# A change to a kernel

A Trainium2 kernel in Tile. Each change is traced through the code before it is run; then its result is given, and at the end why.

## The inputs

From the reference program:

~~~python
D_MODEL = 1024
BATCH = 1
SEQ = 1024
DEPTH = 1
N_ATT_HEADS = 8
HEAD_DIM = 64
ATT_WIDTH = N_ATT_HEADS * HEAD_DIM
Q_BLOCK = 128
CONV_WIDTH = 512
CONV_K = 3
N_GROUPS = 4
EXPERTS_PER_GROUP = 4
N_EXPERTS = N_GROUPS * EXPERTS_PER_GROUP
TOP_K_IN_GROUP = 2
D_EXPERT = 256
PLE_DIM = 256
EPS = 1e-6
NEG_INF = -1e30
PROJ_SIZES = (ATT_WIDTH, ATT_WIDTH, ATT_WIDTH, N_ATT_HEADS,
              CONV_WIDTH, CONV_WIDTH, CONV_WIDTH, D_MODEL, D_MODEL)
PROJ_WIDTH = 3 * ATT_WIDTH + N_ATT_HEADS + 3 * CONV_WIDTH + 2 * D_MODEL
kernel_name = "hybrid_fox_shortconv_hmoe_block"
_drawn_inputs = setup_inputs
def setup_inputs(seed: int = 0) -> dict:
    key = jax.random.key(seed)
    ks = jax.random.split(key, 24)
    L, D = DEPTH, D_MODEL
    f32 = jnp.float32
    def nrm(k, shape, scale):
        return jax.random.normal(k, shape, f32) * scale
    def gain(k, shape):
        return 1.0 + 0.05 * jax.random.normal(k, shape, f32)
    return {
        "x": nrm(ks[0], (BATCH, SEQ, D), 1.0),
        "p": nrm(ks[1], (DEPTH, BATCH, SEQ, PLE_DIM), 1.0),
        "attn_norm_g": gain(ks[2], (L, D)),
        "w_in": nrm(ks[3], (L, D, PROJ_WIDTH), D ** -0.5),
        "b_f": 1.0 + 3.0 * jax.random.uniform(ks[4], (L, N_ATT_HEADS), f32),
        "q_norm_g": gain(ks[5], (L, HEAD_DIM)),
        "k_norm_g": gain(ks[6], (L, HEAD_DIM)),
        "conv_w": nrm(ks[7], (L, CONV_K, CONV_WIDTH), CONV_K ** -0.5),
        "w_out_att": nrm(ks[8], (L, ATT_WIDTH, D), ATT_WIDTH ** -0.5),
        "w_out_conv": nrm(ks[9], (L, CONV_WIDTH, D), CONV_WIDTH ** -0.5),
        "w_o": nrm(ks[10], (L, D, D), D ** -0.5),
        "ffn_norm_g": gain(ks[11], (L, D)),
        "w_rg": nrm(ks[12], (L, D, N_GROUPS), D ** -0.5),
        "b_rg": nrm(ks[13], (L, N_GROUPS), 0.01),
        "w_re": nrm(ks[14], (L, D, N_EXPERTS), D ** -0.5),
        "b_re": nrm(ks[15], (L, N_EXPERTS), 0.01),
        "w_gate": nrm(ks[16], (L, N_EXPERTS, D, D_EXPERT), D ** -0.5),
        "w_up": nrm(ks[17], (L, N_EXPERTS, D, D_EXPERT), D ** -0.5),
        "w_down": nrm(ks[18], (L, N_EXPERTS, D_EXPERT, D), D_EXPERT ** -0.5),
        "ple_norm_g": gain(ks[19], (L, D)),
        "w_pg": nrm(ks[20], (L, D, D), D ** -0.5),
        "w_ple": nrm(ks[21], (L, PLE_DIM, D), PLE_DIM ** -0.5),
    }
def setup_inputs(seed=0):
    import zlib
    import numpy as np
    out = dict(_drawn_inputs(seed))
    spreads = {}
    factors = {'q_norm_g': 4.421, 'k_norm_g': 4.69, 'b_rg': 7.815, 'b_re': 7.338, 'ple_norm_g': 6.962}
    for name, (base, spread) in spreads.items():
        noise = np.random.default_rng([zlib.crc32(name.encode()), seed]).standard_normal(out[name].shape)
        drawn = base * np.exp(spread * noise) if base else spread * noise
        out[name] = __import__('jax').numpy.asarray(drawn.astype(out[name].dtype))
    for name, factor in factors.items():
        out[name] = (out[name] * factor).astype(out[name].dtype)
    return out
~~~

## The kernel

This version passes the check below. Parts that the changes do not touch are left out, as marked.

~~~python
from contextlib import ExitStack
import concourse.bass as bass
import concourse.tile as tile
from concourse import mybir
from concourse.bass import ds
from concourse._compat import with_exitstack
F32 = mybir.dt.float32
F32R = mybir.dt.float32r
BF = mybir.dt.bfloat16
FP16 = mybir.dt.float16
I32 = mybir.dt.int32
AF = mybir.ActivationFunctionType
ALU = mybir.AluOpType
AX = mybir.AxisListType
PSUM = bass.MemoryType.PSUM
S = 1024
D = 1024
NT = 8
H = 8
DH = 64
PAIRS = 4
E = 16
C = 176
EPS = 1e-6
EARLY = [26, 27, 28, 29, 30, 31, 31, 31]
WARM = 60
LOOK = 300
GPOOL = [3, 4, 5, 6, 7]
XGB = 4
POB = 4
NEG = -1e30
@with_exitstack
def trunk_layer(ctx: ExitStack, tc: tile.TileContext, x, wq0, wq, wc, wgb, wga, wA, wB, wo, wr,
                we, wpg, wple, pT, vecs, gains, out, dbg=None):
    nc = tc.nc
    dbg = dbg or {}
    def dump(name, ap, dst=None):
        if name in dbg:
            nc.sync.dma_start(dbg[name] if dst is None else dst(dbg[name]), ap)
    def f(ap):
        return ap.bitcast(F32)
    def pool(stack, name, bufs=1, **kw):
        return stack.enter_context(tc.tile_pool(name=name, bufs=bufs, reuse_waits="tile", **kw))
    const = pool(ctx, "const")
    ps = pool(ctx, "ps", space=PSUM)
    yatt = tc.dram_tile([4, 128, S], F32, name="yatt")
    sga_d = tc.dram_tile([8, 128, S], F32, name="sga")
    cgb_d = tc.dram_tile([8, 128, S], F32, name="cgb")
    h2_d = tc.dram_tile([S, D], F32, name="h2d")
    mark_d = tc.dram_tile([1, 1], F32, name="mark")
    pl_d = tc.dram_tile([S, D], F32, name="pld")
    JB = C // 128
    Y_d = tc.dram_tile([E * C, D], F32, name="Yd")
    Yo_d = tc.dram_tile([(8 - JB) * E * 128, D], F32, name="Yod")
    brow = [tc.dram_tile([8, 256 * (s + 1)], F32, name=f"brow{s}") for s in range(4)]
    vt = const.tile([128, 48], F32, name="vt")
    nc.sync.dma_start(vt, vecs)
    gq = const.tile([128, 1], F32, name="gq")
    nc.vector.tensor_scalar(gq, vt[:, 0:1], DH ** -0.5, None, op0=ALU.mult)
    gk = vt[:, 1:2]
    identF = const.tile([128, 128], F32, name="identF")
    nc.gpsimd.memset(identF, 1.0)
    nc.gpsimd.affine_select(identF, identF, pattern=[[1, 128]], compare_op=ALU.is_equal, fill=0.0,
                            base=0, channel_multiplier=-1)
    identB = const.tile([128, 128], BF, name="identB")
# ... lines 66 to 68 left out
    maskB = const.tile([128, 128], BF, name="maskB")
# ... lines 70 to 72 left out
    mh = const.tile([128, 1], F32, name="mh")
    nc.vector.memset(mh, -0.5)
    def rsqrt(dst, src, n, parts, bias=EPS):
        nc.vector.tensor_scalar(dst, src, 1.0 / n, bias, op0=ALU.mult, op1=ALU.add)
        nc.gpsimd.tensor_tensor(dst, dst, mh.to_broadcast(parts), op=ALU.pow)
    def split(hi, lo, src, lo_eng=None):
        nc.scalar.activation(hi, src, AF.Copy)
        (lo_eng or nc.vector).tensor_tensor(lo, src, f(hi), op=ALU.subtract)
    def mm3(acc, whi, wlo, xhi, xlo, k, nk):
        nc.tensor.matmul(acc, lhsT=whi, rhs=xhi, start=k == 0, stop=False)
        nc.tensor.matmul(acc, lhsT=whi, rhs=xlo, start=False, stop=False)
        nc.tensor.matmul(acc, lhsT=wlo, rhs=xhi, start=False, stop=k == nk - 1)
    def bank(tag, bufs):
        return ps.tile([128, 512], F32, name=tag, tag=tag, bufs=bufs)
    def acc_bank():
        return bank("acc", 2)
    def tr_bank():
        return bank("tr", 2)
    def s_bank():
        return bank("s", 3)
    def o_bank():
        return bank("o", 1)
    def row_norm(work, xt, gb, ht, xg=None):
        junk = [s_bank(), s_bank()]
        ss = work.tile([128, 4], F32, name="rn_ss", bufs=2)
        for i in range(2):
            nc.scalar.activation(junk[i], xt[:, i * 512:(i + 1) * 512], AF.Square,
                                 accum_out=ss[:, i:i + 1])
        nc.vector.tensor_tensor(ss[:, 2:3], ss[:, 0:1], ss[:, 1:2], op=ALU.add)
        rsqrt(ss[:, 3:4], ss[:, 2:3], D, [128, 1])
        if gb is None:
            nc.scalar.activation(ht, xt if xg is None else xg, AF.Copy, scale=ss[:, 3:4])
        else:
            nc.vector.scalar_tensor_tensor(ht, xt, ss[:, 3:4], gb, op0=ALU.mult, op1=ALU.mult)
        return ss[:, 3:4]
    def transpose_split(src, hi, lo):
        for g in range(2):
            tr = tr_bank()
            for c in range(4):
                nc.tensor.transpose(tr[:, c * 128:(c + 1) * 128],
                                    src[:, (4 * g + c) * 128:(4 * g + c + 1) * 128], identF)
            t3 = tr.rearrange("p (c t) -> p c t", c=4)
            split(hi[:, 4 * g:4 * g + 4], lo[:, 4 * g:4 * g + 4], t3)
    hstack = ExitStack()
    hp = pool(hstack, "hT")
    hTh = hp.tile([128, 8, S], F32R, name="hTh")
    hTl = hp.tile([128, 8, S], F32R, name="hTl")
    astack = ExitStack()
    ap_ = pool(astack, "att", side="right")
    gA = ap_.tile([128, D], F32, name="base", bufs=3)
    ones8 = ap_.tile([8, 512], F32, name="ones8")
    nc.vector.memset(ones8, 1.0)
    cs = ap_.tile([8, S], F32, name="cs")
    def tokens_load(t):
        xt = ap_.tile([128, D], F32, name="P", bufs=5)
        nc.sync.dma_start(xt, x[t * 128:(t + 1) * 128, :])
        return xt
    def tokens_in(t, xt=None):
        if xt is None:
            xt = tokens_load(t)
        if t in GPOOL:
            nc.gpsimd.tensor_tensor(xg := ap_.tile([128, D], F32, name="base", bufs=3), xt, gA, op=ALU.mult)
            row_norm(ap_, xt, None, xg, xg)
            xt = xg
        else:
            row_norm(ap_, xt, gA, xt)
        dump("h", xt, lambda d: d[t * 128:(t + 1) * 128, :])
        transpose_split(xt, hTh[:, :, t * 128:(t + 1) * 128], hTl[:, :, t * 128:(t + 1) * 128])
    def wq_raw(p, k):
        raw = ap_.tile([128, 392], F32, name="wraw", bufs=3)
        if p == 0:
            nc.sync.dma_start(raw, wq0[:, k, :])
        else:
            nc.sync.dma_start(raw[:, :384], wq[p - 1, :, k, :])
        return raw
    def load_wq(p, raws=None):
        w = 392 if p == 0 else 384
        ws = []
        for k in range(8):
# ... lines 152 to 155 left out
            wh = ap_.tile([128, 392], F32R, name="wqh", bufs=9)
            wl = ap_.tile([128, 392], F32R, name="wql", bufs=9)
# ... lines 158 to 160 left out
    def project(p, t, w, ws, V, fz):
# ... lines 162 to 169 left out
        sq = ap_.tile([128, 256], F32, name="sq", bufs=2)
        nc.scalar.activation(sq, acc[:, :256], AF.Square)
        ss = ap_.tile([128, 8], F32, name="ss", bufs=2)
        nc.vector.tensor_reduce(ss[:, 0:4], sq.rearrange("p (h d) -> p h d", h=4), axis=AX.X, op=ALU.add)
        rsqrt(ss[:, 4:8], ss[:, 0:4], DH, [128, 4])
        qn = ap_.tile([128, 4, 2, DH], F32, name="qn", bufs=2)
        nc.vector.tensor_tensor(
            qn, acc[:, :256].rearrange("p (h d) -> p h d", h=4)[:, :, None, :].to_broadcast([128, 4, 2, DH]),
            ss[:, 4:8][:, :, None, None].to_broadcast([128, 4, 2, DH]), op=ALU.mult)
        vv = acc[:, 256:384].rearrange("p (h d) -> p h d", h=2)
        nc.scalar.activation(V[:, :, t, 0:DH], vv, AF.Copy)
        nc.vector.tensor_tensor(V[:, :, t, DH:], vv, f(V[:, :, t, 0:DH]), op=ALU.subtract)
        if p == 0:
            nc.scalar.activation(fz[:, t % 4, :], acc[:, 384:392], AF.Copy)
        return qn
    def finish(p, t, qn, Qh, Ql, K):
        i = t % 2
        tok = slice(t * 128, (t + 1) * 128)
        tr = tr_bank()
        for n in range(4):
            nc.tensor.transpose(tr[:, n * 128:(n + 1) * 128], qn[:, n].rearrange("p a d -> p (a d)"), identF)
        t4 = tr.rearrange("p (n t) -> p n t", n=4)
        q = slice(i * 128, (i + 1) * 128)
        nc.scalar.activation(Qh[:, :, q], t4[:, 0:2], AF.Copy, scale=gq)
        nc.vector.scalar_tensor_tensor(Ql[:, :, q], t4[:, 0:2], gq, f(Qh[:, :, q]),
                                       op0=ALU.mult, op1=ALU.subtract)
        nc.scalar.activation(K[:, :, tok], t4[:, 2:4], AF.Copy, scale=gk)
        nc.vector.scalar_tensor_tensor(K[64:128, :, tok], t4[64:128, 2:4], gk[64:128], f(K[64:128, :, tok]),
                                       op0=ALU.mult, op1=ALU.subtract)
    def forget(hf, fz):
        tmp = ap_.tile([128, 4, 512], F32, name="K", bufs=2)
        z, e, L, u = [tmp[:8, i] for i in range(4)]
        tr = tr_bank()
        for i in range(4):
            nc.tensor.transpose(tr[:8, i * 128:(i + 1) * 128], fz[:, i, :], identF)
        nc.vector.tensor_scalar(z, tr[:8], vt[:8, 34:35], None, op0=ALU.add)
        nc.vector.scalar_tensor_tensor(e, z, -1.0, z, op0=ALU.mult, op1=ALU.min)
        nc.scalar.activation(e, e, AF.Exp)
        nc.vector.tensor_scalar(u, e, 1.0, -1.0, op0=ALU.add, op1=ALU.add)
        nc.scalar.activation(L, e, AF.Ln, bias=1.0)
        nc.vector.tensor_tensor(e, e, u, op=ALU.subtract)
        nc.scalar.activation(u, L, AF.Exp, scale=-1.0)
        nc.vector.tensor_tensor(e, e, u, op=ALU.mult)
        nc.vector.tensor_tensor(L, L, e, op=ALU.add)
        nc.vector.scalar_tensor_tensor(L, z, 0.0, L, op0=ALU.min, op1=ALU.subtract)
        c0 = hf * 512
        nc.vector.tensor_tensor_scan(cs[:, c0:c0 + 512], ones8, L,
                                     0.0 if hf == 0 else cs[:, c0 - 1:c0], op0=ALU.mult, op1=ALU.add)
        rows = ap_.tile([128, 2, S], F32, name="V", bufs=2)
        for i, s in enumerate((2 * hf, 2 * hf + 1)):
            n = 256 * (s + 1)
            nc.gpsimd.tensor_scalar(rows[:8, i, :n], cs[:, :n], -1.0, cs[:, 256 * s:256 * s + 1],
                                    op0=ALU.mult, op1=ALU.add)
            nc.scalar.dma_start(brow[s], rows[:8, i, :n])
    def attend_s(p, s, hd, Qh, Ql, K):
        n = 256 * (s + 1)
        base = ap_.tile([128, S], F32, name="base", bufs=3)
        nc.sync.dma_start(base[:, :n], brow[s][2 * p + hd:2 * p + hd + 1, :].to_broadcast([128, n]))
        P = []
        for i in range(2):
            qt = 2 * s + i
            nk = (qt + 1) * 128
            pt = ap_.tile([128, S], F32, name="P", bufs=5)
            st = ap_.tile([128, 8], F32, name="st", bufs=4)
            q = slice(i * 128, (i + 1) * 128)
            nch = 0
            for c0 in range(0, n, 512):
                cw = min(512, n - c0)
                valid = min(cw, nk - c0)
                sb = s_bank()
                diag = c0 <= qt * 128 < c0 + cw
# ... lines 241 to 259 left out
    def attend_v(p, s, hd, P, V):
        ob = o_bank()
        for g in range(s + 1):
# ... lines 263 to 270 left out
            ph = ap_.tile([128, 2, 256], F32R, name="ph", bufs=3)
            pl = ap_.tile([128, 2, 256], F32R, name="pl", bufs=3)
# ... lines 273 to 284 left out
        yl = ap_.tile([128, 256], F32, name="yl", bufs=1)
        y = ap_.tile([64, 256], F32, name="yo", bufs=2)
# ... lines 287 to 293 left out
    LEAD = 7
    def block_in(m):
        p, t = blocks[m]
        if t == 0:
            W8[p] = load_wq(p, raw0 if p == 0 else None)
            st8["K", p] = ap_.tile([128, 2, S], F32R, name="K", bufs=2)
            st8["V", p] = ap_.tile([128, 2, 8, 128], F32R, name="V", bufs=2)
        if t % 2 == 0:
            s = t // 2
            st8["Q", p, s] = (ap_.tile([128, 2, 256], F32R, name="Qh", bufs=4),
                              ap_.tile([128, 2, 256], F32R, name="Ql", bufs=4))
            if p == 0 and s % 2 == 0:
                st8["f", s // 2] = ap_.tile([128, 4, 8], F32, name="fz", bufs=2)
        st8["qn", m] = project(p, t, *W8[p], st8["V", p], st8.get(("f", t // 4)))
    def block_out(m):
        p, t = blocks[m]
        finish(p, t, st8.pop(("qn", m)), *st8["Q", p, t // 2], st8["K", p])
        if p == 0 and t % 4 == 3:
            forget(t // 4, st8["f", t // 4])
    def scores(n):
        p, s, hd = units[n]
        st8["P", n] = attend_s(p, s, hd, *st8["Q", p, s], st8["K", p])
    def values(n):
        p, s, hd = units[n]
        attend_v(p, s, hd, st8.pop(("P", n)), st8["V", p])
    def early_gate(j):
        ws = []
        for k0 in range(0, 8, 3):
            kn = min(3, 8 - k0)
            raw = ap_.tile([128, 392], F32, name="wraw", bufs=3)
            nc.sync.dma_start(raw[:, :kn * 128], wga[j][:, k0 * 128:(k0 + kn) * 128])
            wh = ap_.tile([128, 392], F32R, name="wqh", bufs=9)
            wl = ap_.tile([128, 392], F32R, name="wql", bufs=9)
            split(wh[:, :kn * 128], wl[:, :kn * 128], raw[:, :kn * 128], nc.gpsimd)
            ws += [(wh[:, i * 128:(i + 1) * 128], wl[:, i * 128:(i + 1) * 128]) for i in range(kn)]
        sg = ap_.tile([128, S], F32, name="K", bufs=2)
# ... lines 330 to 370 left out
    yh = yp.tile([128, 4, S], F32R, name="yh")
    yl_ = yp.tile([128, 4, S], F32R, name="yl")
    cstack = ExitStack()
    cp = pool(cstack, "conv", side="right")
    def wpiece(pl_, src, kn, bufs, rawbufs):
        raw = pl_.tile([128, 1024], F32, name="wraw", bufs=rawbufs)
        nc.sync.dma_start(raw, src)
        wh = pl_.tile([128, 1024], F32R, name="wh", bufs=bufs)
        wl = pl_.tile([128, 1024], F32R, name="wl", bufs=bufs)
        split(wh, wl, raw)
        return (wh.rearrange("p (k m) -> p k m", k=kn), wl.rearrange("p (k m) -> p k m", k=kn))
    def feat_mm(wp, h):
        acc = acc_bank()
        for k in range(8):
            mm3(acc, wp[0][:, k], wp[1][:, k], hTh[:, k, h * 512:(h + 1) * 512],
                hTl[:, k, h * 512:(h + 1) * 512], k, 8)
        return acc
    wC = wpiece(cp, wc[0, 0], 8, 4, 3)
    bmh = cp.tile([128, 4, S], F32R, name="bmh")
    bml = cp.tile([128, 4, S], F32R, name="bml")
    sgs = [cp.tile([128, S], F32, name="sg", bufs=2)]
    for j in range(4):
# ... lines 393 to 396 left out
        Ct = cp.tile([128, S], F32, name="Ct", bufs=1)
        cu = cp.tile([128, S + 2], F32, name="cu", bufs=2)
        tt = cp.tile([128, S], F32, name="tt", bufs=2)
# ... lines 400 to 418 left out
    for j in range(8):
# ... lines 420 to 422 left out
        sg = sgs.pop() if sgs else cp.tile([128, S], F32, name="sg", bufs=2)
# ... lines 424 to 433 left out
    for p in range(4):
        yr = cp.tile([128, 1024], F32, name="wraw", bufs=3)
# ... lines 436 to 441 left out
    mTh = mp.tile([128, 8, S], F32R, name="mTh")
    mTl = mp.tile([128, 8, S], F32R, name="mTl")
# ... lines 444 to 446 left out
    late = [ep.tile([128, S], F32, name=n) for n in ("ga1", "gb1")]
    late += [ep.tile([128, S], F32R, name=n) for n in ("wh1", "wl1")]
    def gates_in(j):
        g = [late[i] if j == 1 else ep.tile([128, S], F32, name=f"g{'ab'[i]}{j % 2}") for i in range(2)]
        for t, d in zip(g, (sga_d, cgb_d)):
            nc.sync.dma_start(t, d[j])
        nc.scalar.activation(g[0], g[0], AF.Sigmoid)
        return g
    def wA_in(i):
        raw = ep.tile([128, 1024], F32, name="wraw")
        nc.sync.dma_start(raw, wA[i])
        wh, wl = late[2:] if i == 1 else [ep.tile([128, 1024], F32R, name=f"w{c}{i % 2}") for c in "hl"]
        split(wh, wl, raw)
        return [w.rearrange("p (k m) -> p k m", k=4) for w in (wh, wl)]
    with tc.high_priority(offset=LOOK):
        wAp = wA_in(0)
        gates = gates_in(0)
    for j in range(8):
# ... lines 465 to 468 left out
        for h in range(2):
# ... lines 470 to 474 left out
            nc.gpsimd.tensor_tensor(ga[:, hs], ga[:, hs], gb[:, hs], op=ALU.add)
            split(mTh[:, j, hs], mTl[:, j, hs], ga[:, hs])
    estack.close()
    ystack.close()
    xp = pool(ctx, "x2", side="right")
    x2 = xp.tile([128, NT, D], F32, name="x2")
    lg = xp.tile([128, NT, 20], F32, name="lg")
    for t in range(NT):
        nc.sync.dma_start(x2[:, t], x[t * 128:(t + 1) * 128, :])
    plep = pool(ctx, "ple", side="right")
    wpl = plep.tile([128, 2, D], F32, name="wpl")
    gp = pool(ctx, "route", side="right")
    rstack = ExitStack()
    rt = pool(rstack, "rt", side="right")
    pstack = ExitStack()
    plp0 = pool(pstack, "ple0", side="right")
    pTs = [pl_.tile([128, 2, 512], F32, name=f"pT{h}") for h, pl_ in enumerate((plp0, plep))]
    fstack = ExitStack()
    fp = pool(fstack, "fw", side="right")
    wrt = fp.tile([128, 8, 20], F32, name="wrt")
    nc.sync.dma_start(wrt, wr)
    nc.vector.tensor_tensor(wrt, wrt, vt[:, 40:48, None].to_broadcast([128, 8, 20]), op=ALU.mult)
    wos = []
    for k in range(8):
        raw = wp_.tile([128, D], F32, name="woraw", bufs=1)
        nc.sync.dma_start(raw, wo[:, k, :])
        wh = wp_.tile([128, D], F32R, name="woh", bufs=8)
        wl = wp_.tile([128, D], F32R, name="wol", bufs=8)
        split(wh, wl, raw)
        wos.append((wh, wl))
    def out_proj(t, h):
        tok = slice(t * 128, (t + 1) * 128)
        hs = slice(h * 512, (h + 1) * 512)
        a = acc_bank()
        for k in range(8):
            wh, wl = wos[k]
            nc.tensor.matmul(a, lhsT=mTh[:, k, tok], rhs=wh[:, hs], start=k == 0, stop=False)
            nc.tensor.matmul(a, lhsT=mTl[:, k, tok], rhs=wh[:, hs], start=False, stop=False)
            nc.tensor.matmul(a, lhsT=mTh[:, k, tok], rhs=wl[:, hs], start=False, stop=k == 7)
        nc.vector.tensor_tensor(x2[:, t, hs], a, x2[:, t, hs], op=ALU.add)
    def norm2(t):
        h2 = fp.tile([128, D], F32, name="h2", bufs=2)
        rs = row_norm(fp, x2[:, t], None, h2)
        nc.scalar.dma_start(h2_d[t * 128:(t + 1) * 128, :], h2)
        return rs
    def x2_t(t, g):
        xT = fp.tile([128, 4, 128], F32, name="x2T", bufs=2)
        tr = tr_bank()
        for c in range(4):
            nc.tensor.transpose(tr[:, c * 128:(c + 1) * 128], x2[:, t, (4 * g + c) * 128:(4 * g + c + 1) * 128], identF)
        if g:
            nc.vector.tensor_copy(xT.rearrange("p c t -> p (c t)"), tr)
        else:
            nc.scalar.activation(xT.rearrange("p c t -> p (c t)"), tr, AF.Copy)
        return xT
    def router_mm(t, xT, rs):
        rb = o_bank()
        for k in range(8):
            nc.tensor.matmul(rb[:, :20], lhsT=xT[k // 4][:, k % 4], rhs=wrt[:, k], start=k == 0, stop=k == 7)
        nc.vector.scalar_tensor_tensor(lg[:, t], rb[:, :20], rs, vt[:, 14:34], op0=ALU.mult, op1=ALU.add)
    def gt(name, shape, dt=F32):
        return gp.tile([128] + shape, dt, name=name)
    def bc(ap, shape):
        return ap.to_broadcast([128] + shape)
    V_ = nc.vector
    desc = gt("desc", [4])
# ... lines 541 to 558 left out
    slot = gt("slot", [2, NT])
    loc = gt("loc", [2, NT])
    loci = gt("loci", [2, NT], I32)
    NM = 16 * -(-C // 128)
    toki = gt("toki", [NM], I32)
    seen = gt("seen", [E], BF)
    CUT = 6
# ... lines 566 to 571 left out
    def slot_table(tb, new, n, a, b, last):
        w = b - a
        for c in range(2):
            for t in range(w):
                A = new([128], FP16)
                B = new([n], FP16)
                V_.tensor_scalar(A, lane, jlo[:, c, a + t:a + t + 1], None, op0=ALU.is_equal)
                V_.tensor_scalar(B, lane[:, :n], slot[:, c, a + t:a + t + 1], tokid[:, a + t:a + t + 1],
                                 op0=ALU.is_equal, op1=ALU.mult)
                nc.tensor.matmul(tb[:, :n], lhsT=A, rhs=B, start=c == 0 and t == 0 and a == 0,
                                 stop=last and c == 1 and t == w - 1)
    def place(ts, hi):
        V_.scalar_tensor_tensor(jlo[:, :, ts], hi, -128.0, rank[:, :, ts], op0=ALU.mult, op1=ALU.add)
        V_.scalar_tensor_tensor(slot[:, :, ts], hi, float(E), eid[:, :, ts], op0=ALU.mult, op1=ALU.add)
    def route(a, b, tb):
        n = b - a
        ts = slice(a, b)
        def tmp(name, shape, dt=F32):
            return rt.tile([128] + shape, dt, name=f"{name}{a}")
        x = lg[:, ts].rearrange("p t (s e) -> p (t s) e", e=4)
        G = tmp("G", [5 * n, 4, 4], BF)
        Q = tmp("Q", [5 * n, 4, 4], BF)
        xj, xi = bc(x[:, :, None, :], [5 * n, 4, 4]), bc(x[:, :, :, None], [5 * n, 4, 4])
        V_.tensor_tensor(Q, xj, xi, op=ALU.is_equal)
        V_.tensor_tensor(G, xj, xi, op=ALU.is_gt)
        V_.tensor_tensor(Q, Q, bc(low[:, None], [5 * n, 4, 4]), op=ALU.mult)
        V_.tensor_tensor(G, G, Q, op=ALU.add)
        cr = tmp("cr", [5 * n * 4])
        V_.tensor_reduce(cr, G.rearrange("p s i j -> p (s i) j"), axis=AX.X, op=ALU.add)
        R = tmp("R", [2, n, 5, 4], BF)
        V_.tensor_tensor(R.rearrange("p c t s e -> p c (t s e)"), bc(cr[:, None], [2, 20 * n]),
                         bc(both[:, :, None], [2, 20 * n]), op=ALU.is_equal)
        OH = tmp("OH", [2, n, 4, 4], BF)
# ... lines 605 to 633 left out
        slot_table(tb, lambda sh, dt: rt.tile([128] + sh, dt, name=f"oh{sh[0]}", bufs=4), NM,
# ... lines 635 to 664 left out
    for t in range(NT):
        out_proj(t, 0)
        if t:
            xT = [x2_t(t - 1, g) for g in range(2)]
        out_proj(t, 1)
        if t:
            router_mm(t - 1, xT, rs)
        rs = norm2(t)
        if t == 4:
            nc.sync.dma_start(wpl, wple)
            for h in range(2):
                nc.sync.dma_start(pTs[h], pT[:, :, h * 512:(h + 1) * 512])
        if t == CUT:
            gates1 = route(0, CUT, tb)
    with tc.high_priority():
        router_mm(NT - 1, [x2_t(NT - 1, g) for g in range(2)], rs)
        route2 = route(CUT, NT, tb)
        V_.tensor_copy(toki, tb[:, :NM])
    gates1()
    route2()
    dump("x2", x2, lambda d: d.rearrange("(t p) d -> p t d", p=128))
    dump("lg", lg)
    fstack.close()
    mstack.close()
    wq_ = pool(ctx, "wring")
    def wring(src):
        raw = wq_.tile([128, 1024], F32, name="wraw", bufs=2)
        nc.sync.dma_start(raw, src)
        wh = wq_.tile([128, 1024], F32R, name="wh", bufs=10)
        wl = wq_.tile([128, 1024], F32R, name="wl", bufs=10)
        split(wh, wl, raw)
        return wh, wl
    dump("toki", toki)
    dump("loci", loci)
# ... lines 699 to 703 left out
    cT = o_bank()
    nc.tensor.transpose(cT[:1, :128], cnt[:, 0:1], identF)
    cnt1 = gp.tile([1, 4], F32, name="cnt1")
    V_.tensor_reduce(cnt1[:, 0:1], cT[:1, :128], axis=AX.X, op=ALU.max)
    over = gp.tile([1, 1], I32, name="over")
    V_.tensor_scalar(over, cnt1[:, 0:1], float(C), None, op0=ALU.is_ge)
    def ple(t, po_pool):
        po = po_pool.tile([128, D], F32, name="po", bufs=POB if t < 4 else 2)
        for h in range(2):
            hs = slice(h * 512, (h + 1) * 512)
            a = acc_bank()
            for k in range(2):
                nc.tensor.matmul(a, lhsT=pTs[t // 4][:, k, (t % 4) * 128:(t % 4 + 1) * 128], rhs=wpl[:, k, hs],
                                 start=k == 0, stop=k == 1)
            if h or t < 4:
                nc.scalar.activation(po[:, hs], a, AF.Copy)
            else:
                V_.tensor_copy(po[:, hs], a)
        nc.scalar.dma_start(pl_d[t * 128:(t + 1) * 128, :], po)
    pop = pool(pstack, "po", side="right")
    for t in range(4):
        ple(t, pop)
    pstack.close()
    rstack.close()
    xstack = ExitStack()
    xq = pool(xstack, "moe", side="right")
    def wraw(src):
        raw = xq.tile([128, 1024], F32, name="wgu", bufs=5)
        nc.sync.dma_start(raw, src)
        return raw
    def expert_in(n, idx):
        tiles = [(0, 128)] if n <= 128 else [(0, 128), (128, n - 128)]
        xg = []
        for b, (o, r) in enumerate(tiles):
            xt = xq.tile([128, D], F32, name="xg", bufs=XGB)
            nc.gpsimd.indirect_dma_start(out=xt[:r], out_offset=None, in_=h2_d,
                                         in_offset=bass.IndirectOffsetOnAxis(ap=idx[b][:r], axis=0))
            xg.append(xt)
        return tiles, xg
    def expert_t(n, tiles, xg):
        xT = xq.tile([128, 8, C], F32, name="xT", bufs=2)
        for g in range(4):
            tr = tr_bank()
            t3 = tr.rearrange("p (c t) -> p c t", c=2)
            for c in range(2):
                d = 2 * g + c
                for b, (o, r) in enumerate(tiles):
                    nc.tensor.transpose(t3[:, c, o:o + r], xg[b][:r, d * 128:(d + 1) * 128], identF[:r, :r])
            if g % 2:
                for d in range(2 * g, 2 * g + 2):
                    nc.scalar.activation(xT[:, d, :n], t3[:, d % 2, :n], AF.Copy, scale=vt[:, 40 + d:41 + d])
            else:
                V_.tensor_tensor(xT[:, 2 * g:2 * g + 2, :n], t3[:, :, :n],
                                 bc(vt[:, 40 + 2 * g:42 + 2 * g, None], [2, n]), op=ALU.mult)
        return xT
    def expert_hid(n, xT, src, raws=None):
        hid = []
        for ft in range(2):
            ab = []
            for u in range(2):
                w = (raws.pop(0) if raws else wraw(src(2 * ft + u))).rearrange("p (k m) -> p k m", k=8)
                a = acc_bank() if u == 0 else bank("s", 3)
                for k in range(8):
                    nc.tensor.matmul(a[:, :n], lhsT=w[:, k], rhs=xT[:, k, :n], start=k == 0, stop=k == 7)
                ab.append(a)
            sg = xq.tile([128, C], F32, name="sg", bufs=2)
            nc.scalar.activation(sg[:, :n], ab[0][:, :n], AF.Sigmoid)
            V_.tensor_tensor(sg[:, :n], ab[0][:, :n], sg[:, :n], op=ALU.mult)
            V_.tensor_tensor(sg[:, :n], ab[1][:, :n], sg[:, :n], op=ALU.mult)
            hh = xq.tile([128, C], F32R, name="hh", bufs=4)
            hl = xq.tile([128, C], F32R, name="hl", bufs=4)
            split(hh[:, :n], hl[:, :n], sg[:, :n])
            hid.append((hh, hl))
        return hid
    def expert_out(tiles, hid, src, ydst, anchor=None):
        with ExitStack() as held:
            if anchor is not None:
                held.enter_context(tc.issue_after(anchor))
            wd = [wring(src(4)), wring(src(5))]
        for b, (o, r) in enumerate(tiles):
            yt = xq.tile([128, D], F32, name="yt", bufs=2)
            for h in range(2):
                hs = slice(h * 512, (h + 1) * 512)
                a = bank("s", 3)
                for k in range(2):
                    hh, hl = hid[k]
                    wh, wl = wd[k]
                    nc.tensor.matmul(a[:r], lhsT=hh[:, o:o + r], rhs=wh[:, hs], start=k == 0, stop=False)
                    nc.tensor.matmul(a[:r], lhsT=hl[:, o:o + r], rhs=wh[:, hs], start=False, stop=False)
                    nc.tensor.matmul(a[:r], lhsT=hh[:, o:o + r], rhs=wl[:, hs], start=False, stop=k == 1)
                if h:
                    nc.scalar.activation(yt[:r, hs], a[:r], AF.Copy)
                else:
                    V_.tensor_copy(yt[:r, hs], a[:r])
            nc.scalar.dma_start(ydst(b, r), yt[:r])
    def idx_of(e):
        return [toki[:, e:e + 1], toki[:, E + e:E + e + 1]]
    raws = [wraw(we[0, :, i * 1024:(i + 1) * 1024]) for i in range(4)]
    xin = {e: expert_in(C, idx_of(e)) for e in range(2)}
    mark = nc.sync.dma_start(mark_d, xin[0][1][1][0:1, 0:1])
    xTs = {0: expert_t(C, *xin[0])}
    wps = []
    for e in range(E):
        def src(i):
            return we[e, :, i * 1024:(i + 1) * 1024]
        if e >= E - 4:
            wps += [wring(wpg[:, k, :]) for k in range(2 * (e - E + 4), 2 * (e - E + 5))]
        if e + 2 < E:
            xin[e + 2] = expert_in(C, idx_of(e + 2))
        hid = expert_hid(C, xTs.pop(e), src, raws)
        if e + 1 < E:
            xTs[e + 1] = expert_t(C, *xin[e + 1])
        expert_out(xin.pop(e)[0], hid, src, lambda b, r: Y_d[e * C + b * 128:e * C + b * 128 + r, :],
                   mark.ins if e < 5 else None)
    ov = nc.values_load(over[0:1, 0:1], min_val=0, max_val=1,
                        skip_runtime_bounds_check_because="a comparison gives 0 or 1")
    with tc.If(ov > 0):
        tball = xq.tile([128, 128], I32, name="tball")
        thr = xq.tile([128, 7], F32, name="thr")
        nc.gpsimd.iota(thr, pattern=[[128, 7]], base=128, channel_multiplier=0, allow_small_or_imprecise_dtypes=True)
        cmp = xq.tile([128, 2 * NT, 7], F32, name="cmp")
        V_.tensor_tensor(cmp, bc(rank.rearrange("p c t -> p (c t)")[:, :, None], [2 * NT, 7]),
                         bc(thr[:, None, :], [2 * NT, 7]), op=ALU.is_ge)
        jhi = xq.tile([128, 2, NT], F32, name="jhi")
        V_.tensor_reduce(jhi.rearrange("p c t -> p (c t)"), cmp, axis=AX.X, op=ALU.add)
        place(slice(0, NT), jhi)
        tb2 = bank("s", 3)
        slot_table(tb2, lambda sh, dt: xq.tile([128] + sh, dt, name="xg", bufs=XGB), 128, 0, NT, True)
        V_.tensor_copy(tball, tb2[:, :128])
        with tc.For_i(JB * E, 8 * E, E) as jb:
            with tc.For_i(0, E) as ev:
                ix = xq.tile([128, 1], I32, name="ix")
                V_.tensor_copy(ix, tball[:, ds(jb + ev, 1)])
                def src(i):
                    return we[ds(ev, 1), :, i * 1024:(i + 1) * 1024].rearrange("a p m -> (a p) m")
                tl, xg = expert_in(128, [ix])
                hid = expert_hid(128, expert_t(128, tl, xg), src)
                expert_out(tl, hid, src, lambda b, r: Yo_d[ds((jb + ev - JB * E) * 128, 128), :])
        ro = xq.tile([128, 2, NT], F32, name="ro")
        go = xq.tile([128, 2, NT], F32, name="go")
        lo_ = xq.tile([128, 2, NT], I32, name="lo_")
        V_.scalar_tensor_tensor(go, rank, float(C), gate.rearrange("p t c -> p c t"), op0=ALU.is_ge, op1=ALU.mult)
        V_.tensor_scalar(ro, jhi, float(JB), float(-JB), op0=ALU.max, op1=ALU.add)
        V_.scalar_tensor_tensor(ro, ro, float(E), eid, op0=ALU.mult, op1=ALU.add)
        V_.scalar_tensor_tensor(ro, ro, 128.0, jlo, op0=ALU.mult, op1=ALU.add)
        V_.tensor_copy(lo_, ro)
        for t in range(NT):
            for c in range(2):
                yg = xq.tile([128, D], F32, name="xg", bufs=XGB)
                nc.gpsimd.indirect_dma_start(out=yg, out_offset=None, in_=Yo_d,
                                             in_offset=bass.IndirectOffsetOnAxis(ap=lo_[:, c, t:t + 1], axis=0))
                V_.scalar_tensor_tensor(x2[:, t], yg, go[:, c, t:t + 1], x2[:, t], op0=ALU.mult, op1=ALU.add)
    xstack.close()
    ip = pool(ctx, "fin", side="right")
    gP = ip.tile([128, D], F32, name="gP")
    nc.sync.dma_start(gP, gains[2:3, :].to_broadcast([128, D]))
    def mix(t):
        for c in range(2):
            yg = ip.tile([128, D], F32, name="yg", bufs=4)
            nc.gpsimd.indirect_dma_start(out=yg, out_offset=None, in_=Y_d,
                                         in_offset=bass.IndirectOffsetOnAxis(ap=loci[:, c, t:t + 1], axis=0))
            V_.scalar_tensor_tensor(x2[:, t], yg, gate_m[:, c, t:t + 1], x2[:, t], op0=ALU.mult, op1=ALU.add)
        h3 = ip.tile([128, D], F32, name="h3", bufs=2)
        row_norm(ip, x2[:, t], gP, h3)
        h3h = ip.tile([128, 8, 128], F32R, name="h3h", bufs=2)
        h3l = ip.tile([128, 8, 128], F32R, name="h3l", bufs=2)
        transpose_split(h3, h3h, h3l)
        return h3h, h3l
    def final(t, h3h, h3l):
        tok = slice(t * 128, (t + 1) * 128)
        plt = ip.tile([128, D], F32, name="plt", bufs=2)
        nc.sync.dma_start(plt, pl_d[tok, :])
        ot = ip.tile([128, D], F32, name="ot", bufs=2)
        for h in range(2):
            hs = slice(h * 512, (h + 1) * 512)
            a = acc_bank()
            for k in range(8):
                wh, wl = wps[k]
                nc.tensor.matmul(a, lhsT=h3h[:, k], rhs=wh[:, hs], start=k == 0, stop=False)
                nc.tensor.matmul(a, lhsT=h3l[:, k], rhs=wh[:, hs], start=False, stop=False)
                nc.tensor.matmul(a, lhsT=h3h[:, k], rhs=wl[:, hs], start=False, stop=k == 7)
            nc.scalar.activation(ot[:, hs], a, AF.Sigmoid)
            V_.tensor_tensor(ot[:, hs], ot[:, hs], plt[:, hs], op=ALU.mult)
            V_.tensor_tensor(ot[:, hs], ot[:, hs], x2[:, t, hs], op=ALU.add)
        nc.scalar.dma_start(out[0, tok, :], ot)
    with tc.high_priority():
        hs_ = mix(0)
    for t in range(4, NT):
        ple(t, ip)
    for t in range(NT):
        nx = mix(t + 1) if t + 1 < NT else None
        final(t, *hs_)
        hs_ = nx
def layouts(i):
# ... lines 898 to 900 left out
    def kmaj(w):
        return w.reshape(w.shape[0] // 128, 128, w.shape[1]).transpose(1, 0, 2)
    w_in = kmaj(a["w_in"][0])
    q, k, v, fl, B_, C_, u_, ga, gb = np.split(w_in, [512, 1024, 1536, 1544, 2056, 2568, 3080, 4104], axis=2)
    def pair(p):
        s = slice(p * 128, (p + 1) * 128)
        return [q[:, :, s], k[:, :, s], v[:, :, s]]
    def chunks(w, n):
        m = w.shape[2] // n
        return np.stack([w[:, :, j * m:(j + 1) * m].reshape(128, -1) for j in range(n)])
    o = {}
    o["x"] = a["x"][0]
    o["wq0"] = np.concatenate(pair(0) + [fl], axis=2)
    o["wq"] = np.stack([np.concatenate(pair(p), axis=2) for p in range(1, 4)])
    o["wc"] = np.stack([chunks(C_, 4), chunks(u_, 4), chunks(B_, 4)], axis=1)
    o["wgb"], o["wga"] = chunks(gb, 8), chunks(ga, 8)
    o["wA"], o["wB"] = chunks(kmaj(a["w_out_att"][0]), 4), chunks(kmaj(a["w_out_conv"][0]), 4)
    o["wo"] = kmaj(a["w_o"][0])
    o["wr"] = np.concatenate([kmaj(a["w_rg"][0]), kmaj(a["w_re"][0])], axis=2)
    ex = []
    for e in range(16):
        g, u = kmaj(a["w_gate"][0, e]), kmaj(a["w_up"][0, e])
        d = kmaj(a["w_down"][0, e])
        ex.append(np.concatenate([z[:, :, s].reshape(128, -1) for s in (slice(0, 128), slice(128, 256))
                                  for z in (g, u)] + [d[:, 0], d[:, 1]], axis=1))
    o["we"] = np.stack(ex)
    o["wpg"], o["wple"] = kmaj(a["w_pg"][0]), kmaj(a["w_ple"][0])
    o["pT"] = kmaj(a["p"][0, 0].T)
    vecs = np.zeros((128, 48), np.float32)
    vecs[:, 0] = np.tile(a["q_norm_g"][0], 2)
    vecs[:, 1] = np.tile(a["k_norm_g"][0], 2)
    for j in range(4):
        for t in range(3):
            vecs[:, 2 + 3 * j + t] = a["conv_w"][0, t, j * 128:(j + 1) * 128]
    vecs[:, 14:18] = a["b_rg"][0][None]
    vecs[:, 18:34] = a["b_re"][0][None]
    vecs[:8, 34] = a["b_f"][0]
    vecs[:, 40:48] = a["ffn_norm_g"][0].reshape(8, 128).T
    o["vecs"] = vecs
    o["gains"] = np.stack([a["attn_norm_g"][0], a["ffn_norm_g"][0], a["ple_norm_g"][0]])
    return {n: ac(z) for n, z in o.items()}
_ORDER = ["x", "wq0", "wq", "wc", "wgb", "wga", "wA", "wB", "wo", "wr", "we", "wpg", "wple", "pT", "vecs", "gains"]
def kernel(**inputs):
    import concourse.bacc as _bacc
    import concourse.tile as _tile
    from concourse import mybir as _mybir
    from concourse.bass_utils import run_bass_kernel_spmd as _run
    nc = _bacc.Bacc("TRN2", target_bir_lowering=False, num_devices=1)
    arrays, args = {}, []
    laid = layouts(inputs)
    for name in _ORDER:
        a = laid[name]
        arrays[f"in_{name}_dram"] = a
        args.append(nc.dram_tensor(f"in_{name}_dram", a.shape, _mybir.dt.from_np(a.dtype), kind="ExternalInput").ap())
    args.append(nc.dram_tensor("out_0_dram", (1, 1024, 1024), _mybir.dt.float32, kind="ExternalOutput").ap())
    with _tile.TileContext(nc) as tc:
        trunk_layer(tc, *args)
    r = _run(nc, [arrays], core_ids=[0])
    return r.results[0]["out_0_dram"]
~~~

## The check

Each version is built for the chip and then run in the instruction-level simulator with its race detector on. The run must end, and the outputs must be finite and agree with the reference within bounds. A version can fail by a data race, a semaphore race, a deadlock, NaN or inf, wrong values, a read of memory that it has not written, or a refusal by the build. The simulator fills memory that was never written with NaN and refuses most reads of bytes that still belong to an earlier tile. Tile gives a tile its slot at its first write; tiles of one tag take their slots in the order in which the code first writes them, while other ready work may be reordered; a deadlock over slots is found when the kernel is built.

## Change 1, to the kernel above

~~~diff
--- before.py
+++ after.py
@@ -23,8 +23,11 @@
 C = 176
 EPS = 1e-6
 EARLY = [26, 27, 28, 29, 30, 31, 31, 31]
-WARM = 60
+WARM = 30
 LOOK = 300
+RAWB = 4
+RING = 10
+PAD = 192
 GPOOL = [3, 4, 5, 6, 7]
 XGB = 4
 POB = 4
@@ -53,7 +56,7 @@
     Y_d = tc.dram_tile([E * C, D], F32, name="Yd")
     Yo_d = tc.dram_tile([(8 - JB) * E * 128, D], F32, name="Yod")
     brow = [tc.dram_tile([8, 256 * (s + 1)], F32, name=f"brow{s}") for s in range(4)]
-    vt = const.tile([128, 48], F32, name="vt")
+    vt = const.tile([128, 56], F32, name="vt")
     nc.sync.dma_start(vt, vecs)
     gq = const.tile([128, 1], F32, name="gq")
     nc.vector.tensor_scalar(gq, vt[:, 0:1], DH ** -0.5, None, op0=ALU.mult)
@@ -197,23 +200,23 @@
         nc.vector.scalar_tensor_tensor(K[64:128, :, tok], t4[64:128, 2:4], gk[64:128], f(K[64:128, :, tok]),
                                        op0=ALU.mult, op1=ALU.subtract)
     def forget(hf, fz):
-        tmp = ap_.tile([128, 4, 512], F32, name="K", bufs=2)
-        z, e, L, u = [tmp[:8, i] for i in range(4)]
+        tmp = ap_.tile([128, 5, 4, 8], F32, name="ft", bufs=1)
+        z, e, L, u, w = [tmp[:, i] for i in range(5)]
+        nc.vector.tensor_tensor(z, fz, vt[:, None, 48:56].to_broadcast([128, 4, 8]), op=ALU.add)
+        nc.vector.scalar_tensor_tensor(e, z, -1.0, z, op0=ALU.mult, op1=ALU.min)
+        nc.scalar.activation(e, e, AF.Exp)
+        nc.scalar.activation(L, e, AF.Ln, bias=1.0)
+        nc.vector.tensor_scalar(w, e, 1.0, None, op0=ALU.add)
+        nc.vector.scalar_tensor_tensor(u, w, -1.0, e, op0=ALU.add, op1=ALU.subtract)
+        nc.vector.reciprocal(w, w)
+        nc.vector.tensor_tensor(u, u, w, op=ALU.mult)
+        nc.vector.tensor_tensor(L, L, u, op=ALU.subtract)
+        nc.vector.scalar_tensor_tensor(L, z, 0.0, L, op0=ALU.min, op1=ALU.subtract)
         tr = tr_bank()
         for i in range(4):
-            nc.tensor.transpose(tr[:8, i * 128:(i + 1) * 128], fz[:, i, :], identF)
-        nc.vector.tensor_scalar(z, tr[:8], vt[:8, 34:35], None, op0=ALU.add)
-        nc.vector.scalar_tensor_tensor(e, z, -1.0, z, op0=ALU.mult, op1=ALU.min)
-        nc.scalar.activation(e, e, AF.Exp)
-        nc.vector.tensor_scalar(u, e, 1.0, -1.0, op0=ALU.add, op1=ALU.add)
-        nc.scalar.activation(L, e, AF.Ln, bias=1.0)
-        nc.vector.tensor_tensor(e, e, u, op=ALU.subtract)
-        nc.scalar.activation(u, L, AF.Exp, scale=-1.0)
-        nc.vector.tensor_tensor(e, e, u, op=ALU.mult)
-        nc.vector.tensor_tensor(L, L, e, op=ALU.add)
-        nc.vector.scalar_tensor_tensor(L, z, 0.0, L, op0=ALU.min, op1=ALU.subtract)
+            nc.tensor.transpose(tr[:8, i * 128:(i + 1) * 128], L[:, i], identF)
         c0 = hf * 512
-        nc.vector.tensor_tensor_scan(cs[:, c0:c0 + 512], ones8, L,
+        nc.vector.tensor_tensor_scan(cs[:, c0:c0 + 512], ones8, tr[:8],
                                      0.0 if hf == 0 else cs[:, c0 - 1:c0], op0=ALU.mult, op1=ALU.add)
         rows = ap_.tile([128, 2, S], F32, name="V", bufs=2)
         for i, s in enumerate((2 * hf, 2 * hf + 1)):
@@ -491,6 +494,8 @@
     pTs = [pl_.tile([128, 2, 512], F32, name=f"pT{h}") for h, pl_ in enumerate((plp0, plep))]
     fstack = ExitStack()
     fp = pool(fstack, "fw", side="right")
+    gF = fp.tile([128, D], F32, name="gF")
+    nc.sync.dma_start(gF, gains[1:2, :].to_broadcast([128, D]))
     wrt = fp.tile([128, 8, 20], F32, name="wrt")
     nc.sync.dma_start(wrt, wr)
     nc.vector.tensor_tensor(wrt, wrt, vt[:, 40:48, None].to_broadcast([128, 8, 20]), op=ALU.mult)
@@ -514,7 +519,7 @@
         nc.vector.tensor_tensor(x2[:, t, hs], a, x2[:, t, hs], op=ALU.add)
     def norm2(t):
         h2 = fp.tile([128, D], F32, name="h2", bufs=2)
-        rs = row_norm(fp, x2[:, t], None, h2)
+        rs = row_norm(fp, x2[:, t], gF, h2)
         nc.scalar.dma_start(h2_d[t * 128:(t + 1) * 128, :], h2)
         return rs
     def x2_t(t, g):
@@ -687,12 +692,12 @@
     fstack.close()
     mstack.close()
     wq_ = pool(ctx, "wring")
-    def wring(src):
-        raw = wq_.tile([128, 1024], F32, name="wraw", bufs=2)
+    def wring(src, lo_eng=None):
+        raw = wq_.tile([128, 1024], F32, name="wraw", bufs=RAWB)
         nc.sync.dma_start(raw, src)
-        wh = wq_.tile([128, 1024], F32R, name="wh", bufs=10)
-        wl = wq_.tile([128, 1024], F32R, name="wl", bufs=10)
-        split(wh, wl, raw)
+        wh = wq_.tile([128, 1024], F32R, name="wh", bufs=RING)
+        wl = wq_.tile([128, 1024], F32R, name="wl", bufs=RING)
+        split(wh, wl, raw, lo_eng)
         return wh, wl
     dump("toki", toki)
     dump("loci", loci)
@@ -708,7 +713,7 @@
     over = gp.tile([1, 1], I32, name="over")
     V_.tensor_scalar(over, cnt1[:, 0:1], float(C), None, op0=ALU.is_ge)
     def ple(t, po_pool):
-        po = po_pool.tile([128, D], F32, name="po", bufs=POB if t < 4 else 2)
+        po = po_pool.tile([128, D], F32, name="ot", bufs=POB if t < 4 else 3)
         for h in range(2):
             hs = slice(h * 512, (h + 1) * 512)
             a = acc_bank()
@@ -727,10 +732,6 @@
     rstack.close()
     xstack = ExitStack()
     xq = pool(xstack, "moe", side="right")
-    def wraw(src):
-        raw = xq.tile([128, 1024], F32, name="wgu", bufs=5)
-        nc.sync.dma_start(raw, src)
-        return raw
     def expert_in(n, idx):
         tiles = [(0, 128)] if n <= 128 else [(0, 128), (128, n - 128)]
         xg = []
@@ -741,7 +742,8 @@
             xg.append(xt)
         return tiles, xg
     def expert_t(n, tiles, xg):
-        xT = xq.tile([128, 8, C], F32, name="xT", bufs=2)
+        xT = xq.tile([128, 8, PAD + C], F32R, name="xT", bufs=2)
+        nc.gpsimd.memset(f(xT[:, :, n:PAD]), 0.0)
         for g in range(4):
             tr = tr_bank()
             t3 = tr.rearrange("p (c t) -> p c t", c=2)
@@ -749,23 +751,30 @@
                 d = 2 * g + c
                 for b, (o, r) in enumerate(tiles):
                     nc.tensor.transpose(t3[:, c, o:o + r], xg[b][:r, d * 128:(d + 1) * 128], identF[:r, :r])
-            if g % 2:
-                for d in range(2 * g, 2 * g + 2):
-                    nc.scalar.activation(xT[:, d, :n], t3[:, d % 2, :n], AF.Copy, scale=vt[:, 40 + d:41 + d])
-            else:
-                V_.tensor_tensor(xT[:, 2 * g:2 * g + 2, :n], t3[:, :, :n],
-                                 bc(vt[:, 40 + 2 * g:42 + 2 * g, None], [2, n]), op=ALU.mult)
+            split(xT[:, 2 * g:2 * g + 2, :n], xT[:, 2 * g:2 * g + 2, PAD:PAD + n], t3[:, :, :n])
         return xT
-    def expert_hid(n, xT, src, raws=None):
+    def gate_up(src):
+        return [wring(src(i), nc.gpsimd if i < 0 else None) for i in range(4)]
+    def expert_hid(n, xT, ws):
         hid = []
         for ft in range(2):
             ab = []
             for u in range(2):
-                w = (raws.pop(0) if raws else wraw(src(2 * ft + u))).rearrange("p (k m) -> p k m", k=8)
+                wh, wl = [w.rearrange("p (k m) -> p k m", k=8) for w in ws[2 * ft + u]]
                 a = acc_bank() if u == 0 else bank("s", 3)
                 for k in range(8):
-                    nc.tensor.matmul(a[:, :n], lhsT=w[:, k], rhs=xT[:, k, :n], start=k == 0, stop=k == 7)
-                ab.append(a)
+                    def full():
+                        nc.tensor.matmul(a[:, :PAD + n], lhsT=wh[:, k], rhs=xT[:, k, :PAD + n], start=k == 0,
+                                         stop=k == 7)
+                    if k < 7:
+                        full()
+                    nc.tensor.matmul(a[:, :PAD], lhsT=wl[:, k], rhs=xT[:, k, :PAD], start=False, stop=False)
+                    if k == 7:
+                        full()
+                lo = xq.tile([128, C], F32, name="lo", bufs=4)
+                nc.scalar.activation(lo[:, :n], a[:, PAD:PAD + n], AF.Copy)
+                V_.tensor_tensor(lo[:, :n], a[:, :n], lo[:, :n], op=ALU.add)
+                ab.append(lo)
             sg = xq.tile([128, C], F32, name="sg", bufs=2)
             nc.scalar.activation(sg[:, :n], ab[0][:, :n], AF.Sigmoid)
             V_.tensor_tensor(sg[:, :n], ab[0][:, :n], sg[:, :n], op=ALU.mult)
@@ -775,11 +784,8 @@
             split(hh[:, :n], hl[:, :n], sg[:, :n])
             hid.append((hh, hl))
         return hid
-    def expert_out(tiles, hid, src, ydst, anchor=None):
-        with ExitStack() as held:
-            if anchor is not None:
-                held.enter_context(tc.issue_after(anchor))
-            wd = [wring(src(4)), wring(src(5))]
+    def expert_out(tiles, hid, src, ydst):
+        wd = [wring(src(4), nc.gpsimd), wring(src(5), nc.gpsimd)]
         for b, (o, r) in enumerate(tiles):
             yt = xq.tile([128, D], F32, name="yt", bufs=2)
             for h in range(2):
@@ -798,23 +804,25 @@
             nc.scalar.dma_start(ydst(b, r), yt[:r])
     def idx_of(e):
         return [toki[:, e:e + 1], toki[:, E + e:E + e + 1]]
-    raws = [wraw(we[0, :, i * 1024:(i + 1) * 1024]) for i in range(4)]
+    def we_src(e):
+        return lambda i: we[e, :, i * 1024:(i + 1) * 1024]
+    ws = gate_up(we_src(0))
     xin = {e: expert_in(C, idx_of(e)) for e in range(2)}
     mark = nc.sync.dma_start(mark_d, xin[0][1][1][0:1, 0:1])
     xTs = {0: expert_t(C, *xin[0])}
-    wps = []
     for e in range(E):
-        def src(i):
-            return we[e, :, i * 1024:(i + 1) * 1024]
-        if e >= E - 4:
-            wps += [wring(wpg[:, k, :]) for k in range(2 * (e - E + 4), 2 * (e - E + 5))]
-        if e + 2 < E:
-            xin[e + 2] = expert_in(C, idx_of(e + 2))
-        hid = expert_hid(C, xTs.pop(e), src, raws)
-        if e + 1 < E:
-            xTs[e + 1] = expert_t(C, *xin[e + 1])
-        expert_out(xin.pop(e)[0], hid, src, lambda b, r: Y_d[e * C + b * 128:e * C + b * 128 + r, :],
-                   mark.ins if e < 5 else None)
+        with ExitStack() as held:
+            if e < 3:
+                held.enter_context(tc.issue_after(mark.ins))
+            if e:
+                ws = gate_up(we_src(e))
+            if e + 2 < E:
+                xin[e + 2] = expert_in(C, idx_of(e + 2))
+            hid = expert_hid(C, xTs.pop(e), ws)
+            if e + 1 < E:
+                xTs[e + 1] = expert_t(C, *xin[e + 1])
+            expert_out(xin.pop(e)[0], hid, we_src(e), lambda b, r: Y_d[e * C + b * 128:e * C + b * 128 + r, :])
+    wps = [wring(wpg[:, k, :]) for k in range(8)]
     ov = nc.values_load(over[0:1, 0:1], min_val=0, max_val=1,
                         skip_runtime_bounds_check_because="a comparison gives 0 or 1")
     with tc.If(ov > 0):
@@ -837,7 +845,7 @@
                 def src(i):
                     return we[ds(ev, 1), :, i * 1024:(i + 1) * 1024].rearrange("a p m -> (a p) m")
                 tl, xg = expert_in(128, [ix])
-                hid = expert_hid(128, expert_t(128, tl, xg), src)
+                hid = expert_hid(128, expert_t(128, tl, xg), gate_up(src))
                 expert_out(tl, hid, src, lambda b, r: Yo_d[ds((jb + ev - JB * E) * 128, 128), :])
         ro = xq.tile([128, 2, NT], F32, name="ro")
         go = xq.tile([128, 2, NT], F32, name="go")
@@ -873,7 +881,7 @@
         tok = slice(t * 128, (t + 1) * 128)
         plt = ip.tile([128, D], F32, name="plt", bufs=2)
         nc.sync.dma_start(plt, pl_d[tok, :])
-        ot = ip.tile([128, D], F32, name="ot", bufs=2)
+        ot = ip.tile([128, D], F32, name="ot", bufs=3)
         for h in range(2):
             hs = slice(h * 512, (h + 1) * 512)
             a = acc_bank()
@@ -926,7 +934,7 @@
     o["we"] = np.stack(ex)
     o["wpg"], o["wple"] = kmaj(a["w_pg"][0]), kmaj(a["w_ple"][0])
     o["pT"] = kmaj(a["p"][0, 0].T)
-    vecs = np.zeros((128, 48), np.float32)
+    vecs = np.zeros((128, 56), np.float32)
     vecs[:, 0] = np.tile(a["q_norm_g"][0], 2)
     vecs[:, 1] = np.tile(a["k_norm_g"][0], 2)
     for j in range(4):
@@ -934,7 +942,7 @@
             vecs[:, 2 + 3 * j + t] = a["conv_w"][0, t, j * 128:(j + 1) * 128]
     vecs[:, 14:18] = a["b_rg"][0][None]
     vecs[:, 18:34] = a["b_re"][0][None]
-    vecs[:8, 34] = a["b_f"][0]
+    vecs[:, 48:56] = a["b_f"][0][None]
     vecs[:, 40:48] = a["ffn_norm_g"][0].reshape(8, 128).T
     o["vecs"] = vecs
     o["gains"] = np.stack([a["attn_norm_g"][0], a["ffn_norm_g"][0], a["ple_norm_g"][0]])
~~~

### Trace

1. The hunks, in order.
   - `WARM` goes from 60 to 30. `RAWB=4`, `RING=10` and `PAD=192` are new.
   - `vt` grows from 48 to 56 columns.
   - `forget` takes tag `ft` in place of a `K` tile, works token-major, then transposes.
   - `gF` is loaded in pool `fw`, and `norm2` uses it.
   - `wring` has 4 raw slots and a `lo_eng` argument.
   - `po` takes tag `ot`, with 3 slots in `fin`. `wraw`/`wgu` goes.
   - `xT` becomes F32R `[128, 8, 368]` with a memset gap. The gain scaling goes.
   - `gate_up` uses the ring. The gate/up matmuls are split, with new tag `lo`.
   - `issue_after` covers experts 0 to 2, and `wps` moves after the experts.
   - The loop in the `If` uses `gate_up(src)`. `vecs` columns 48:56 hold `b_f`.

2. Bias and `vt`. `vecs[:, 48:56] = a["b_f"][0][None]` fills all 128 rows, and both the tile and the array are 56 wide. `forget` reads `vt[:, None, 48:56].to_broadcast([128, 4, 8])` against `fz` `[128,4,8]`. Column 34 was read only in the removed line of `forget`, as far as the printed lines show.

3. Arithmetic of `forget`. e = exp(-|z|) and w = fl(e+1). u = (w-1)-e is the negated rounding error. log1p(e) ≈ ln(w) + (e-(w-1))/w = L - u/w, which is what `L - u*reciprocal(w)` gives. The Trainium skill (ScalarE: Activation LUTs) states the affine is one fused operation, so `Ln` with bias 1.0 sees this same w. The last line is min(z,0) - L, the log-sigmoid. w lies in [1,2], so the reciprocal is finite.

4. Transposes in `forget`. `L[:, i]` is `[128,8]` and gives `tr[:8, i*128:...]`, i = 0..3, filling 512 columns. The scan reads `ones8` from SBUF and `tr[:8]` from PSUM: a single tensor input from PSUM, so legal on VectorE. The second half starts from `cs[:, 511:512]`, written by the first. Signs and order match the old result.

5. Does giving up a `K` tile disturb slots? Two temporaries leave a 2-slot tag, so only pressure falls. `ft` has one slot; the second call waits for the first call's transposes, which depend on nothing of the second.

6. Space in the attention phase. hT 65536, base 12288, ones8 2048, cs 4096, P 20480, wraw 4704, wqh+wql 28224, sq 2048, qn 4096, K 16384, V 16384, Qh+Ql 16384, ph+pl 12288, yl 1024, yo 2048 make 208032. The small tags are about 512, `ft` is 640, and const (224+32+512+256+256+32) is 1312. The sum is 210496 against about 208 KiB. It fits on printed tiles.

7. Gain. `row_norm(fp, x2[:, t], gF, h2)` takes the `scalar_tensor_tensor` branch and still returns `ss[:, 3:4]`. `h2_d` now carries the gain once, and `expert_t` no longer multiplies by `vt[:, 40+d]`. The router reads `x2` with the scaled `wrt`, so it is unchanged. Row 1 of `gains` is `ffn_norm_g`.
   The `fw` phase gains 4096. Printed: mT 65536, wo 69632, x2+lg 33408, wpl 8192, pT 8192, fw 17088, together 202048. That leaves about 10,800 for const, route and rt; rt has left-out tiles, so the total cannot be closed.

8. Space in the `fin` phase. wring: (4+10+10)·4096 = 98304. fin: gP 4096, yg 16384, h3 8192, h3h 8192, h3l 8192, plt 8192, ot 12288, rn_ss 64, together 65600. x2 32768, lg 640, wpl 8192, pT1 4096 make 45696. The sum is 209600, and const makes 210912. The named route tiles (`slot`, `loc`, `loci`, `rank`, `eid`, `jlo`, `gate`, `gate_m`, `toki`, `lane`, `tokid`, `seen` and the small ones) come to roughly 1500 if `lane` is fp32, giving about 212400 of about 212,800. Some of their declarations are left out. The printed bytes do not exceed the limit, but this place is tight and stays a risk. The moe phase: 98304+45696+57984 plus about 1280 of overflow tiles is 203264, which is less.

9. `xT` coverage. n=176: memset on 176:192, high part on 0:176, low part on 192:368. In the overflow n=128: memset on 128:192, low part on 192:320. The full matmul reads 0:PAD+n, all written. GpSimd writes SBUF only, through an F32 view, and writes zero. Whether the builder objects to a zero written as F32 and read as F32R is not stated.

10. Accumulation. For k=0, `full()` starts over columns 0:368, 1472 bytes, inside one 2 KiB bank; then the `wl` matmul adds on 0:192. k=3 does the same without start. k=7 does `wl` first, then `full()` with stop. Every `wl` write lands on columns already begun, so the written bits are set, by the rule of the Trainium skill (PSUM — Partial Sum Buffer). Columns 0:n hold wh·xh + wl·xh, and columns 192:192+n hold wh·xl. `lo` adds them: the three terms. ScalarE's PSUM read precedes VectorE's on the same bank because VectorE reads `lo`. No bank collision.

11. Slots of `lo`: two per `ft`, four in all, released after the `sg` products. `sg` is still written before its reads, and `hh`/`hl` keep four slots for two live pairs.

12. Ring in the main loop. An expert takes 4+2 = 6 of 10 slots. Expert 0 takes 0..5 and expert 1's `gate_up` the remaining four; its `wd` takes slots freed by expert 0's first matmuls. Expert 15 ends likewise, and `wps` then takes 8. Nothing that releases a slot needs a later ring tile.

13. Does the overflow loop deadlock, as `wps` holds 8 of 10 until `final`? Two slots remain. Tiles 0 and 1 are loaded; the matmuls of ft=0 need only those and `xT`. Tile 2 waits for tile 0's release and tile 3 for tile 1's, then `wd` takes both. The matmuls are traced after the loads but may be scheduled ahead of a blocked load, since they do not depend on it. Two slots suffice.

14. `issue_after(mark.ins)`. `mark` is on sync and needs only `xin[0]`'s second gather. `gate_up(we_src(0))` lies before it and its four raws fit `RAWB`. The gathers are on gpsimd, so no edge points back. `xg`: experts 0 and 1 fill four slots, and expert 2 waits for the transposes of expert 0 and the mark read, both independent of it.

15. `ot` in `fin`: four `ple` tiles and eight `final` tiles share three slots. Each is released by its own DMA out, so there is no cycle. `pl_d` rows are written by `ple` before `final` reads them; both go through tracked tiles. `WARM` acts in left-out lines.

16. Weighing. No certain fault appears. The riskiest new access is the padded `xT` read in `full()`, closed by `nc.gpsimd.memset(f(xT[:, :, n:PAD]), 0.0)`. Residual doubt lies in a refusal by the build, through the `fin` space total or the F32 view. The forecast is that the version passes.

Verdict before the run: it passes the check (chance of passing: 77 in 100).

### Result

The version deadlocked.

~~~text
DeadlockException: Deadlock detected!
Tile wh_11260 (needed by I-11114, BassTileConditionalBlock from kernel.py::828) is waiting for a slot of tag 'wh' (without tag= or offset=, a tile's tag is its name) of pool 'wring' (bufs=10); only 8 of that tag's slots are held (by wh_11061, wh_11067, wh_11073, wh_11079, wh_11085, wh_11091, wh_11097, wh_11103), but this control-flow block can't start until as many are free as its body uses.
If the tiles on a line above must be live at the same time, raise bufs= for their tag or give some of them another tag.
  line 964, in kernel: with _tile.TileContext(nc) as tc:
~~~

## Trying a fix

The block from line 828, I-11114, cannot start because tag `wh` has 10 slots and 8 are held. The eight holders are `wps = [wring(wpg[:, k, :]) for k in range(8)]`, traced before `with tc.If(ov > 0):` and read only by `final`, after the block. That leaves two. Before the change the body took two `wh` tiles, for `wd`, beside the `wgu` tiles. Now `gate_up(src)` adds four, making six traced per pass, and `expert_hid` gets all four loads first. Reuse of two slots inside the body, as step 13 argues, does not help a block that reserves its slots at its start. A repair must keep `wps` off the ring until the block ends. Tag `wl` has the same shape. Loading `wps` after the block cures both without more SBUF, which step 8 finds tight.

~~~diff
--- before.py
+++ after.py
@@ -823,5 +823,4 @@
                 xTs[e + 1] = expert_t(C, *xin[e + 1])
             expert_out(xin.pop(e)[0], hid, we_src(e), lambda b, r: Y_d[e * C + b * 128:e * C + b * 128 + r, :])
-    wps = [wring(wpg[:, k, :]) for k in range(8)]
     ov = nc.values_load(over[0:1, 0:1], min_val=0, max_val=1,
                         skip_runtime_bounds_check_because="a comparison gives 0 or 1")
@@ -862,4 +861,5 @@
                                              in_offset=bass.IndirectOffsetOnAxis(ap=lo_[:, c, t:t + 1], axis=0))
                 V_.scalar_tensor_tensor(x2[:, t], yg, go[:, c, t:t + 1], x2[:, t], op0=ALU.mult, op1=ALU.add)
+    wps = [wring(wpg[:, k, :]) for k in range(8)]
     xstack.close()
     ip = pool(ctx, "fin", side="right")
~~~

Every ring tile before the block belongs to an expert and is released by that expert's splits or matmuls, so all 10 `wh` and `wl` slots can be free. The eight `wps` tiles then fit after the block. The six raw tiles of a pass share four slots, as the many `xg` tiles of the block already share four. No bytes are added. What remains is the tight `fin` total and anything that the deadlock hid, such as numbers never yet compared. A pass is likely. Chance of passing: 83 in 100.

The patched version passed the check.

The run confirms that the order over `wh` and `wl` now builds and that the outputs agree; it does not show how many free slots the block needs, nor was the patched version run on a chip. The patch cures the fault. The sentence "A repair must keep `wps` off the ring until the block ends" was too strict: the message also offers a higher `bufs` or another tag for tiles that must be live together, and fewer held `wps` tiles would leave more slots free. A higher `bufs` or another tag was not tried.

## Why change 1 failed

The deciding rule is in the message: this control-flow block can't start until as many slots of tag `wh` are free as its body uses. Waiting could not free them. `final` multiplies by `h3h` from `mix`, which reads `x2`, and the block writes `x2`, so the block waited for `final` and `final` for the block. In the passing kernel eight `wps` were held too, but the gate and up weights lay in tag `wgu` of pool `moe`.

On a chip. The build stops while the instructions are being ordered, so no program exists and nothing reaches a chip.

The trace in hindsight. Step 13 went wrong. It found the right place and count, "Two slots remain", and then closed with "Two slots suffice", on the ground that "The matmuls are traced after the loads but may be scheduled ahead of a blocked load". It assumed that slots pass from tile to tile inside the `If` while the block is already under way. The slots have to be free before the unit starts.

The clue was the removed `wgu` tag, which had kept the old body at two ring tiles.

Step 12 was also closed too soon. "Nothing that releases a slot needs a later ring tile" fails for `wps`: their release in `final` needs the `x2` that the block writes, and that block uses later ring tiles. The tight `fin` total of step 8 was no obstacle: it did not change with the patch, and the patched version passed.

To carry over. When a change moves loads inside a `tc.If` body onto a ring that tiles live across the block also use, subtract the held tiles from `bufs` and compare the rest with the slots that the body uses. More tiles than slots do not by themselves stop a block: in the patched version the six raw tiles of a pass go through the four slots of `wraw`. Do not count on slots being handed over inside the block to let it start.
